# A change to a kernel

A Trainium2 kernel in raw Bass. Each change is traced through the code before it is run; then its result is given, and at the end why.

## The inputs

From the reference program:

~~~python
D_MODEL = 1024
BATCH = 1
SEQ = 256
DEPTH = 2
GRID_W = 64
CTX_LEN = 256
NORM_EPS = 1e-6
N_MOD = 6
MLA_HEADS = 8
MLA_NOPE = 64
MLA_ROPE = 32
MLA_V = 64
MLA_Q_LORA = 384
MLA_KV_LORA = 256
ROPE_THETA = 10000.0
Q_BLOCK = 128
ML_HEADS = 4
ML_QK = 32
ML_V = 64
ML_CHUNK = 64
RW_HEADS = 4
RW_N = 64
RW_W_LORA = 64
RW_A_LORA = 64
RW_G_LORA = 128
RW_LN_EPS = 64e-5
N_EXPERTS = 64
TOP_K = 8
N_GROUPS = 8
TOPK_GROUPS = 4
D_EXPERT = 256
D_SHARED = 256
ROUTED_SCALE = 2.5
MOE_BLOCK = 128
MLA_WIDTH = MLA_HEADS * MLA_V
ML_WIDTH = ML_HEADS * ML_V
RW_WIDTH = RW_HEADS * RW_N
N_BRANCHES = 3
MLA_IN = MLA_Q_LORA + MLA_KV_LORA + MLA_ROPE
ML_IN = 2 * ML_HEADS * ML_QK + 2 * ML_WIDTH + 4 * ML_HEADS
RW_IN = 3 * RW_WIDTH + 2 * RW_W_LORA + 2 * RW_A_LORA + RW_G_LORA
GATE_IN = N_BRANCHES * D_MODEL
D_IN = MLA_IN + ML_IN + RW_IN + GATE_IN
IN_SPLIT_IDX = (MLA_IN, MLA_IN + ML_IN, MLA_IN + ML_IN + RW_IN)
MLA_SPLIT_IDX = (MLA_Q_LORA, MLA_Q_LORA + MLA_KV_LORA)
~~~

The reference program's inputs, by name, type and shape:

~~~text
x: float32 [1, 256, 1024]
c: float32 [1, 1024]
ctx: float32 [1, 256, 1024]
c_ctx: float32 [1024]
w_mod: float32 [2, 1024, 6144]
b_mod: float32 [2, 6144]
g_mix: float32 [2, 1024]
g_ffn: float32 [2, 1024]
w_in: float32 [2, 1024, 5680]
g_cq: float32 [2, 384]
w_uq: float32 [2, 384, 768]
g_ckv: float32 [2, 256]
w_uk: float32 [2, 256, 512]
w_uv: float32 [2, 256, 512]
ml_b_i: float32 [2, 2, 4]
ml_b_f: float32 [2, 2, 4]
ml_g_norm: float32 [2, 256]
rw_mu: float32 [2, 1152]
rw_w0: float32 [2, 2, 256]
rw_w2: float32 [2, 2, 64, 256]
rw_a0: float32 [2, 2, 256]
rw_a2: float32 [2, 2, 64, 256]
rw_g2: float32 [2, 128, 256]
rw_k_k: float32 [2, 256]
rw_k_a: float32 [2, 256]
rw_r_k: float32 [2, 4, 64]
rw_lnx_w: float32 [2, 256]
rw_lnx_b: float32 [2, 256]
w_br_mla: float32 [2, 512, 1024]
w_br_ml: float32 [2, 256, 1024]
w_br_rw: float32 [2, 256, 1024]
w_out: float32 [2, 1024, 1024]
w_router: float32 [2, 1024, 64]
router_bias: float32 [2, 64]
w_e_gate: float32 [2, 64, 1024, 256]
w_e_up: float32 [2, 64, 1024, 256]
w_e_down: float32 [2, 64, 256, 1024]
w_s_gate: float32 [2, 1024, 256]
w_s_up: float32 [2, 1024, 256]
w_s_down: float32 [2, 256, 1024]
g_final: float32 [1024]
~~~

## The kernel

This version passes the check below. Parts that the changes do not touch are left out, as marked.

~~~python
from contextlib import ExitStack
import numpy as np
import concourse.bass as bass
from concourse import mybir
ALU = mybir.AluOpType
ACT = mybir.ActivationFunctionType
F32 = mybir.dt.float32
I32 = mybir.dt.int32
AX_X = mybir.AxisListType.X
P = 128
L = 2
D = 1024
KD = D // P
TC = 256
TX = 256
T = TC + TX
TT = T // P
EPS = 1e-6
HEADS, NOPE, ROPE, DV = 8, 64, 32, 64
# ... lines 20 to 26 left out
E, TOPK, NG, TOPG = 64, 8, 8, 4
FE = 256
ROUTED_SCALE = 2.5
BLK = 64
NOV = 64
TOKENS = (T, TX)
BIG = 1e30
ROUND = 12582912.0
# ... lines 35 to 70 stand in the diff
CH_MLA, CH_UQ, CH_ML, CH_RW, CH_MERGE, CH_OUT = 12, 14, 15, 17, 20, 28
N_CH = 30
CH_COLS = [CHUNK] * 12 + [4096, 4096, 3072, 4096, 3072, 4096, 4096, 1024] + [4096] * 10
MOD_FIRST = 4
_late = [[(l, j) for j in range(MOD_FIRST, N_MOD_CH)] + [(l + 1, j) for j in range(MOD_FIRST) if l + 1 < L] for l in range(L)]
MOD_AT = [[v[n * len(v) // 4:(n + 1) * len(v) // 4] for n in range(4)] for v in _late]
ORDER_OF_USE = [[(l, j) for j in range(0 if l == 0 else MOD_FIRST, N_CH) if not MOD_FIRST <= j < N_MOD_CH] for l in range(L)]
for _l in range(L):
# ... lines 79 to 106 left out
class Chain:
    def __init__(self, eng, sem):
        self.eng, self.sem, self.n = eng, sem, 0
    def add(self, ins):
        self.n += 1
        ins.then_inc(self.sem, 1)
    def settle(self):
        self.eng.wait_ge(self.sem, self.n)
    def link(self, ins):
        self.add(ins)
        self.settle()
def bcast(ap, axis, n):
    a = ap.unsqueeze(axis)
    shape = list(a.shape)
    shape[axis] = n
    return a.broadcast_to(shape)
def build(nc, xin, consts, smalls, wsm, wst, wexp, out):
    es = ExitStack()
    with es:
        def sb(name, shape, dt=F32):
            return es.enter_context(nc.sbuf_tensor(name, shape, dt))
        def sem(name):
            return es.enter_context(nc.semaphore(name))
        def signals(stage, **per_layer):
            return {n: sem(f"{stage}_{n}") for n in per_layer}, per_layer
        R = sb("resid", [P, KD, T])
        H = sb("normed", [P, KD, T])
        BR = sb("branches", [P, KD, T])
# ... lines 135 to 138 left out
        MOD = sb("modv", [P, 48, 2])
# ... lines 140 to 142 left out
        A = sb("arena", [P, ARENA])
        ps = [es.enter_context(nc.psum_tensor(f"bank{i}", [P, 512], F32)) for i in range(8)]
# ... lines 145 to 152 left out
        def cn(name, n, o=0):
            return CT[:, CN[name] + o:CN[name] + o + n]
        def sm(name, j=0, n=1):
            return S_[:, SM[name] + j:SM[name] + j + n]
        ident, ones, bd = cn("ident", P), cn("ones", P), cn("bd", P)
        def arena(at, *shape):
            n = int(np.prod(shape))
            v = A[:, at:at + n]
            if len(shape) == 2:
                v = v.rearrange("p (a b) -> p a b", b=shape[1])
            if len(shape) == 3:
                v = v.rearrange("p (a b c) -> p a b c", b=shape[1], c=shape[2])
            return v
# ... lines 166 to 169 left out
        consts_in, x_moved = sem("consts_in"), sem("x_in_and_out")
        smalls_in = sem("smalls_in")
        chunk_in = [sem(f"chunk_in{j}") for j in range(RING)]
        flipped, flip_copied = sem("flipped"), sem("flip_copied")
        cond_ready = sem("cond_ready")
        mod_mm, mod_row, mod_turned = sem("mod_mm"), sem("mod_row"), sem("mod_turned")
        NORM = dict(sq=KD, mm=1, rs=1, n=KD, h=2 * KD)
        norm = {n: sem(f"norm_{n}") for n in NORM}
        def nth(w, l):
            return {"mix": 2 * l, "ffn": 2 * l + 1, "fin": 2 * L}[w]
# ... lines 180 to 197 stand in the diff
            for k in range(KD):
                nc.vector.tensor_tensor(H[:, k, c0:], R[:, k, c0:], RS[:, c0:], ALU.mult).then_inc(norm["n"], 1)
        def norm_act_modulate(act, l, w, c0):
            v, shift = (0, 0) if w == "mix" else (1, 24)
            for k in range(KD):
                act.wait_ge(norm["n"], nth(w, l) * NORM["n"] + k + 1)
                for half in range(2):
                    if half * TC < c0:
                        continue
                    part = H[:, k, half * TC:(half + 1) * TC]
                    nc.scalar.activation(part, part, ACT.Identity, scale=AMX[:, v, k, half:half + 1],
                                                          bias=MOD[:, shift + k, half:half + 1]).then_inc(norm["h"], 1)
        def project(pe, bank, weights, j0, n, c0=0):
# ... lines 211 to 224 left out
        def mod_copy(act, l, j, row, bank):
            act.wait_ge(mod_mm, MOD_CHUNKS.index((l, j)) + 1)
            nc.scalar.activation(row[0:98, :], ps[bank][0:98, :], ACT.Copy).then_inc(mod_row, 1)
# ... lines 228 to 257 left out
        def mla_pe(pe, l):
            q0 = queries_from(l)
            def latent(j):
# ... lines 261 to 266 left out
                for k in range(KD):
                    if j == 0:
                        pe.wait_ge(norm["h"], nth("mix", l) * NORM["h"] + 2 * k + 2)
# ... lines 270 to 287 left out
            for j in range(16):
# ... lines 289 to 306 left out
                if j == 0:
                    pe.wait_ge(mla["kr"], l * MLA["kr"] + 1)
                    nc.tensor.matmul(ps[5][64:128, :], cn("dup", 64)[0:64, :], KP[0:64, :], start=True, stop=True).then_inc(mla["kr"], 1)
            pe.wait_ge(mla["kr"], l * MLA["kr"] + 3)
            pe.wait_ge(mla["kve"], l * MLA["kve"] + 8)
            units = units_mla(l)
# ... lines 313 to 347 left out
        def mla_act(act, ch, l):
# ... lines 349 to 354 left out
            def root(g, n):
# ... lines 356 to 358 left out
                nc.scalar.activation(RSL[:, g, c0:], RSL[:, g, c0:], ACT.Exp, scale=-0.5).then_inc(mla["rs"], 1)
# ... lines 360 to 365 left out
            nc.scalar.activation(kT[64:128, :, :], bcast(ps[5][64:128, :], 1, HEADS), ACT.Copy).then_inc(mla["kr"], 1)
# ... lines 367 to 377 left out
            units = units_mla(l)
# ... lines 379 to 385 left out
            for u in range(U):
# ... lines 387 to 390 left out
                nc.scalar.activation(Pb[:, u % 4, 0:nk * P], ps[SCORE_BANK[u % 4]][:, 0:nk * P], ACT.Exp,
                                     bias=st_nm[:, u:u + 1], accum_out=st_sum[:, u:u + 1]).then_inc(mla["ex"], 1)
# ... lines 393 to 396 left out
        def mla_dve(dve, ch, l):
# ... lines 398 to 406 left out
            nc.vector.tensor_tensor(KP[0:64, :], ps[5][0:64, :], cn("cs", T)[0:64, :], ALU.mult).then_inc(mla["kr"], 1)
            for j in range(3, 5):
                scaled(j)
            for h in range(HEADS):
                dve.wait_ge(mla["p"], l * MLA["p"] + h + 1)
                ch.add(nc.vector.tensor_scalar(qT[0:64, h, q0:], ps[h % 5][0:64, q0:], ATT_SCALE, None, ALU.mult))
                nc.vector.scalar_tensor_tensor(qT[64:128, h, q0:], ps[h % 5][64:128, q0:], ATT_SCALE,
                                               cn("cs", T)[64:128, q0:], ALU.mult, ALU.mult).then_inc(mla["qe"], 1)
            units = units_mla(l)
# ... lines 416 to 421 left out
            def pair_out(j):
                c0 = units[0][1] * P
                dve.wait_ge(mla["o"], l * MLA["o"] + per * (j + 1))
                nc.vector.tensor_copy(BR[:, j, c0:], ps[j % 2][:, c0:]).then_inc(mla["oe"], 1)
# ... lines 426 to 471 left out
        def ml_pe(pe, l):
# ... lines 473 to 496 left out
            def stabiliser(u):
                if u >= 2:
                    pe.wait_ge(ml["mbs"], l * ML["mbs"] + u - 1)
                nc.tensor.matmul(ps[MB_BANK[u % 2]][:, t0 * P:], cn("sel", P, u * P), RT[:, 1, t0 * P:], start=True, stop=True).then_inc(ml["mb"], 1)
# ... lines 501 to 546 left out
        def ml_act(act, ch, l):
# ... lines 548 to 551 left out
            nc.scalar.activation(g1[0:64, :], g1[0:64, :], ACT.Ln, bias=1.0).then_inc(ml["ln"], 1)
# ... lines 553 to 740 left out
        def rw_pe(pe, l):
# ... lines 742 to 755 left out
            for d in range(2):
                hd_ = slice(64 * d, 64 * d + 64)
                mods = late_mod(l, d)
                def rows(i):
# ... lines 760 to 776 left out
                for pr in PAIRS:
# ... lines 778 to 787 left out
                    for g in range(4):
                        if pr and g >= 2:
                            pe.wait_ge(rw["msk"], l * RW["msk"] + 8 * d + g - 1)
                        src = (beta if g < 2 else kappa)[pr]
# ... lines 792 to 879 left out
        def rw_act(act, ch, l):
            for j in range(9):
# ... lines 882 to 886 left out
                half = first_half(l, j)
# ... lines 888 to 898 left out
            for d in range(2):
                mods = late_mod(l, d)
                for pr in PAIRS:
# ... lines 902 to 904 left out
                    nc.scalar.activation(aa[pr], ps[2 * pr + 1][:, :], ACT.Sigmoid, bias=sm("a0", 2 * d + pr)).then_inc(rw["sg"], 1)
# ... lines 906 to 909 left out
                for pr in PAIRS:
                    act.wait_ge(rw["gc"], l * RW["gc"] + 2 * d + pr + 1)
                    nc.scalar.activation(ex1[pr], Gp[pr], ACT.Exp, scale=-DEC).then_inc(rw["ex"], 1)
                    nc.scalar.activation(ex2[pr], Gc[pr], ACT.Exp, scale=DEC).then_inc(rw["ex"], 1)
                    nc.scalar.activation(ex3[pr], Gc[pr], ACT.Exp, scale=-DEC).then_inc(rw["ex"], 1)
# ... lines 915 to 925 left out
                for i, c in enumerate(ORDER[d]):
                    act.wait_ge(rw["step"], of_step(l, d, i, "rh", 0))
                    nc.scalar.activation(RH[0][:, i % 2, :], ps[RH_BANK[0]][:, 0:64], ACT.Copy, scale=-1.0).then_inc(rw["step0"], 1)
                    act.wait_ge(rw["step"], of_step(l, d, i, "uu", 0))
                    nc.scalar.activation(UU[0][:, i % 2, :], ps[UU_BANK[0]][:, 0:64], ACT.Copy).then_inc(rw["step0"], 1)
                    if i < NC - 1:
                        act.wait_ge(rw["step"], of_step(l, d, i, "sn", 0))
                        pl = c * C + (C - 1 if d == 0 else 0)
                        nc.scalar.activation(ST[0][:, (i + 1) % 2, :], ps[SN_BANK[0]][:, 0:64], ACT.Copy, scale=ex3[0][:, pl:pl + 1]).then_inc(rw["step0"], 1)
# ... lines 935 to 937 left out
            for pr in range(2):
                act.wait_ge(rw["ys"], l * RW["ys"] + pr + 1)
                ch.link(nc.scalar.activation(sq_[pr][:, c0:], ps[4 + pr][:, c0:], ACT.Ln, scale=1.0 / RN, bias=cn("eps", 1, 1)))
                nc.scalar.activation(sq_[pr][:, c0:], sq_[pr][:, c0:], ACT.Exp, scale=-0.5).then_inc(rw["yr"], 1)
        def rw_dve(dve, ch, l):
# ... lines 943 to 948 left out
            for j in range(9):
                half = first_half(l, j)
# ... lines 951 to 953 left out
                if j:
                    dve.wait_ge(rw["sh"], l * RW["sh"] + j)
                ch.link(nc.vector.tensor_tensor(t, z[:, :, 0:256], z[:, :, 2:258], ALU.add))
                ch.link(nc.vector.tensor_scalar(t, t, hmu[:, j:j + 1], None, ALU.mult))
                nc.vector.scalar_tensor_tensor(seg(Zs[:, j, :])[:, half:, :], z[:, :, 1:257], omu[:, j:j + 1], t, ALU.mult, ALU.add).then_inc(rw["sh"], 1)
            dve.wait_ge(rw["sh"], l * RW["sh"] + 9)
# ... lines 960 to 973 left out
            for d in range(2):
                step = 1 if d == 0 else -1
                for pr in PAIRS:
# ... lines 977 to 979 left out
                    nc.vector.tensor_tensor(Gp[pr], Gc[pr], sgm[pr], ALU.subtract).then_inc(rw["gc"], 1)
# ... lines 981 to 997 left out
                def blocks(v, pr):
                    nc.vector.tensor_tensor(by_chunk(NL[pr]), MB[pr][:, :, 0:64], bcast(cn("lev", 64, 64 * v), 1, NC), ALU.mult).then_inc(rw["nl"], 1)
                for pr in PAIRS:
                    for g in range(4):
# ... lines 1002 to 1004 left out
                        nc.vector.tensor_tensor(dst, ps[SC_BANK[pr][g]][:, :].rearrange("p (c t) -> p c t", c=4)[:, :, 0:n],
                                                bcast(mask[:, 0:n], 1, 4), ALU.mult).then_inc(rw["msk"], 1)
# ... lines 1007 to 1009 left out
                for pr in PAIRS:
                    dve.wait_ge(rw["nl"], l * RW["nl"] + 12 * d + pr + 1)
                    nc.vector.tensor_tensor(by_chunk(X[pr]), bcast(cn("eye", 64), 1, NC), by_chunk(NL[pr]), ALU.subtract).then_inc(rw["xd"], 1)
                for pr in PAIRS:
                    dve.wait_ge(rw["zt"], l * RW["zt"] + 12 * d + pr + 1)
                    dve.wait_ge(rw["xd"], x_is(l, d, 0, pr))
                    nc.vector.tensor_tensor(by_chunk(XT[pr]), bcast(cn("eye", 64), 1, NC), by_chunk(ps[4 + pr][:, :]), ALU.subtract).then_inc(rw["xd"], 1)
                    blocks(1, pr)
                for v in range(1, 6):
# ... lines 1019 to 1022 left out
                    for pr in PAIRS:
                        dve.wait_ge(rw["xd"], xt_is(l, d, v - 1, pr))
                        dve.wait_ge(rw["xu"], l * RW["xu"] + 10 * d + 2 * v + pr - 1)
                        if v < 5:
                            nc.vector.tensor_tensor(XT[pr], XT[pr], ps[2 + pr][:, :], ALU.subtract).then_inc(rw["xd"], 1)
                        dve.wait_ge(rw["xd"], x_is(l, d, v - 1, pr))
                        nc.vector.tensor_tensor(X[pr], X[pr], ps[pr][:, :], ALU.subtract).then_inc(rw["xd"], 1)
# ... lines 1030 to 1058 left out
            for pr in range(2):
# ... lines 1060 to 1064 left out
                nc.vector.tensor_tensor(BR[:, 6 + pr, c0:], YA[:, pr, c0:], ps[6 + pr][:, c0:], ALU.mult).then_inc(rw["out"], 1)
# ... lines 1066 to 1068 left out
        mg, MG = signals("mg", g=24, b=24, sg=24, m=24, o=8, r=8)
        BR_TILES = ((0, 4), (4, 6), (6, 8))
        def mg_pe(pe, l):
            c0 = 0 if l == 0 else TC
            for m in range(KD):
# ... lines 1074 to 1077 left out
                for i in range(3):
# ... lines 1079 to 1081 left out
                    if n >= 4:
                        pe.wait_ge(mg["m"], l * MG["m"] + n - 3)
# ... lines 1084 to 1086 left out
                    last.then_inc(mg["g"], 1)
# ... lines 1088 to 1090 left out
                    last.then_inc(mg["b"], 1)
            pe.wait_ge(mg["m"], l * MG["m"] + 24)
            for m in range(KD):
# ... lines 1094 to 1096 left out
                if m >= 4:
                    pe.wait_ge(mg["r"], l * MG["r"] + m - 3)
# ... lines 1099 to 1101 left out
                last.then_inc(mg["o"], 1)
        def mg_act(act, l):
            c0 = 0 if l == 0 else TC
            for n in range(24):
                act.wait_ge(mg["g"], l * MG["g"] + n + 1)
                if n == 0:
                    act.wait_ge(rw["out"], l * RW["out"] + 2)
                if n >= 2:
                    act.wait_ge(mg["m"], l * MG["m"] + n - 1)
                nc.scalar.activation(gate[:, n % 2, c0:], ps[2 * (n % 4)][:, c0:], ACT.Sigmoid).then_inc(mg["sg"], 1)
        def mg_dve(dve, ch, l):
            c0 = 0 if l == 0 else TC
            dve.wait_ge(rw["out"], l * RW["out"] + 2)
            for n in range(24):
                m, i = divmod(n, 3)
                dve.wait_ge(mg["sg"], l * MG["sg"] + n + 1)
                dve.wait_ge(mg["b"], l * MG["b"] + n + 1)
                br = ps[2 * (n % 4) + 1][:, c0:]
                if i == 0:
                    nc.vector.tensor_tensor(YM[:, m, c0:], br, gate[:, n % 2, c0:], ALU.mult).then_inc(mg["m"], 1)
                else:
                    if n >= 2:
                        dve.wait_ge(mg["m"], l * MG["m"] + n - 1)
                    ch.link(nc.vector.tensor_tensor(gprod[:, n % 2, c0:], br, gate[:, n % 2, c0:], ALU.mult))
                    dve.wait_ge(mg["m"], l * MG["m"] + n)
                    nc.vector.tensor_tensor(YM[:, m, c0:], YM[:, m, c0:], gprod[:, n % 2, c0:], ALU.add).then_inc(mg["m"], 1)
            for m in range(KD):
                dve.wait_ge(mg["o"], l * MG["o"] + m + 1)
                for half in range(c0 // TC, 2):
# ... lines 1131 to 1133 left out
                    if half == 1:
                        last.then_inc(mg["r"], 1)
# ... lines 1136 to 1143 left out
        r_pos, r_over, r_at, r_blk = (arena(5120 + 256 * i, TT, E) for i in range(4))
        r_j, r_h, r_spill = (arena(6144 + 256 * i, TT, E) for i in range(3))
        r_nov, r_incl, r_excl, r_cnt, r_few, r_key, r_beats, r_ties = (arena(6912 + 64 * i, E) for i in range(8))
        r_tab, r_row = arena(7424, 5, E), arena(7744, 5, E)
# ... lines 1148 to 1158 left out
        def ro_pe(pe, l):
            t0 = 0 if l == 0 else TC // P
            for k in range(KD):
                pe.wait_ge(norm["h"], nth("ffn", l) * NORM["h"] + (k + 1) * (2 if l == 0 else 1))
# ... lines 1163 to 1166 left out
            for n, t in enumerate(range(t0, TT)):
                for half in range(2):
                    if n >= 2:
                        pe.wait_ge(ro["hc"], l * RO["hc"] + 2 * (n - 2) + half + 1)
# ... lines 1171 to 1177 left out
                    nc.tensor.matmul(ps[2][:, t * E:(t + 1) * E], cn("before", P) if u == t else ones, r_sel[:, u, :],
                                     start=(u == t0), stop=(u == t))
# ... lines 1180 to 1185 left out
            nc.tensor.matmul(ps[1][:, E:2 * E], ones[0:E, :], r_beats[0:E, :], start=True, stop=True).then_inc(ro["ranked"], 1)
# ... lines 1187 to 1196 left out
            nc.tensor.matmul(ps[3][:, 7 * E:8 * E], ones[0:E, :], r_cnt[0:E, :], start=True, stop=True).then_inc(ro["ranked"], 1)
            shared_gate_up(pe, l, 1)
        def ro_act(act, l):
# ... lines 1200 to 1204 left out
            for n, t in enumerate(range(t0, TT)):
                for half in range(2):
                    act.wait_ge(ro["ht"], l * RO["ht"] + 2 * n + half + 1)
# ... lines 1208 to 1211 left out
        def ro_dve(dve, ch, l):
            t0 = 0 if l == 0 else TC // P
            n_t = TT - t0
# ... lines 1215 to 1233 left out
            def wide(v):
# ... lines 1235 to 1253 left out
            at = PLAN[l]
            U = len(at.all)
            col = slice(0, E)
            dve.wait_ge(ro["pos"], l * RO["pos"] + 1)
            ch.add(V.tensor_tensor(r_key[col, :], ps[3][col, 0:E], cn("pin", E, E * l)[col, :], ALU.max))
            ch.link(V.tensor_scalar(r_cnt[col, :], ps[1][col, 0:E], cn("pin_of", 1, l)[col, :], None, ALU.max))
            ch.add(V.tensor_tensor(r_beats[col, :], r_key[col, :], r_cnt[col, :], ALU.is_lt))
# ... lines 1261 to 1269 stand in the diff
                                       ALU.is_equal, ALU.mult))
            ch.link(V.scalar_tensor_tensor(r_ties[col, :], ps[1][col, E:2 * E], cn("rank_of", 1, l)[col, :], cn("count", E)[col, :], ALU.is_equal, ALU.mult))
            ch.link(V.tensor_reduce(r_n[col, 0:1], r_ties[col, :], AX_X, ALU.add))
# ... lines 1273 to 1305 stand in the diff
            for i, (t, k) in enumerate(chosen):
                ch.add(V.scalar_tensor_tensor(r_junk[:, i % 2, :], r_cs[:, t, :], float(k + 1), r_at[:, t, :], ALU.is_equal, ALU.mult,
                                              accum_out=r_dk[:, t, k:k + 1]))
                ch.settle()
            ch.link(V.tensor_scalar(r_u[:, t0:, :], r_dk[:, t0:, :], 1.0 / P, 0.5 / P - 0.5, ALU.mult, ALU.add))
            ch.link(V.tensor_scalar(r_u[:, t0:, :], r_u[:, t0:, :], ROUND, None, ALU.add))
            ch.link(V.tensor_scalar(r_u[:, t0:, :], r_u[:, t0:, :], ROUND, None, ALU.subtract))
            ch.link(V.scalar_tensor_tensor(r_p[:, t0:, :], r_u[:, t0:, :], -float(P), r_dk[:, t0:, :], ALU.mult, ALU.add))
            for i, (t, k) in enumerate(chosen):
# ... lines 1315 to 1339 left out
        def choice_weights(ch, l, part):
            t0 = 0 if l == 0 else TC // P
            V = nc.vector
            if part == 0:
# ... lines 1344 to 1348 left out
                ch.link(V.tensor_tensor(r_wt[:, t0:, :], r_wt[:, t0:, :], bcast(r_rec[:, t0:], 2, E), ALU.mult))
            else:
                chosen = [(t, k) for t in range(t0, TT) for k in range(TOPK)]
                for i, (t, k) in enumerate(chosen[(part - 1) * len(chosen) // 2:part * len(chosen) // 2]):
                    ch.link(V.scalar_tensor_tensor(r_junk[:, i % 2, :], r_cs[:, t, :], float(k + 1), r_wt[:, t, :], ALU.is_equal, ALU.mult,
                                                   accum_out=WK[:, t, k:k + 1]))
        SH = arena(0, 2 * T)
        XG = [arena(at, D) for at in (1024, 2048, 16384, 17408)]
        XT_ = arena(3072, 2, KD * P)
        SG, HDS, HDT = arena(5120, 2, 2 * P), arena(5632, 2, 2 * P), arena(14336, 2, 2 * P)
# ... lines 1359 to 1365 stand in the diff
        gu_in = [sem(f"gate_up_in{j}") for j in range(4)]
# ... lines 1367 to 1373 stand in the diff
        cb, CB = signals("combine", c=32, flip=8)
        def rest_of(eng, l):
            eng.wait_ge(ro["end"], l * RO["end"] + 2)
            return eng.value_load(BEYOND[0:1, 0:1], min_val=1, max_val=1 + NOV // 2)
        STEPS = {"pe": (("gate_up", 0), ("flip_left", 1), ("flip_right", 1), ("down_left", -1), ("down_right", -1), ("flip_hidden", 0)),
                 "act": (("sigmoid", 0), ("rows", 1), ("out", -1), ("hidden", 0)),
                 "dve": (("silu", 0), ("hidden", 0), ("rows", 1), ("out", -1))}
        COUNT, total = {}, {"pe": 0, "act": 0, "dve": 0}
        for _l in range(L):
# ... lines 1383 to 1398 left out
        def shared_gate_up(pe, l, m):
            c0 = tiles_of(l)[0] * P
            if m == 0:
                pe.wait_ge(sh["w"], l * SHN["w"] + 16)
# ... lines 1403 to 1408 left out
            last.then_inc(sh["gu"], 1)
        def px_sync(sp, l, before):
# ... lines 1411 to 1418 left out
            sp.wait_ge(mg["o"], l * MG["o"] + KD)
            sp.dma_start(GU_W[3], wexp[l, E, :, 0:GU_N]).then_inc(sh["w"], 16)
# ... lines 1421 to 1430 left out
            sp.wait_ge(sh["gu"], l * SHN["gu"] + 2)
            gate_up(chosen[3], 3, gu_in[3])
            sp.wait_ge(sh["hid"], l * SHN["hid"] + 4)
            down(chosen[3], 3, dn_in[3])
            for last_use, kind, p in at.loads:
                e = sp.value_load(EJI[0:1, p:p + 1], min_val=0, max_val=E)
                if kind == "gate_up":
                    sp.wait_ge(un["pe"], after(l, "pe", "gate_up", last_use))
                    gate_up(e, p % 4, gu_in[p % 4])
                else:
                    sp.wait_ge(un["pe"], after(l, "pe", "down_right", last_use))
# ... lines 1442 to 1452 left out
            sp.wait_ge(un["pe"], after(l, "pe", "down_right", len(at.units) - 1))
            sp.dma_start(DN_W[0], wexp[l, E, :, GU_N:]).then_inc(sh["w"], 16)
            for s in range(4):
# ... lines 1456 to 1465 stand in the diff
            U = len(at.units)
            ids_of = IDX[:, 0:at.n, :]
            pool.wait_ge(ro["dk"], l * RO["dk"] + 1)
# ... lines 1469 to 1523 left out
        def px_pe(pe, l, before):
            tiles, at = tiles_of(l), PLAN[l]
            U = len(at.units)
# ... lines 1527 to 1534 stand in the diff
                        last = nc.tensor.transpose(ps[h][:, k * P:(k + 1) * P], XG[s][:, (4 * h + k) * P:(4 * h + k + 1) * P], ident)
                        if freed is not None and h == 0 and k == 0:
                            last.then_inc(freed, 1)
                    last.then_inc(done, 1)
            def gate_up(unit, s, wait_rows):
                for k in range(KD):
                    wait_rows(k)
                    for r0, r1, p in sides(unit):
# ... lines 1543 to 1552 left out
            def down(unit, s, h):
                for k in range(2):
                    for r0, r1, p in sides(unit):
                        wt = DN_W[p % 4].rearrange("p (k m) -> p k m", k=2)
                        last = nc.tensor.matmul(ps[5 + h][r0:r1, :], HDT[:, s, k * P + r0:k * P + r1],
                                                wt[:, k, h * 512:(h + 1) * 512], start=(k == 0), stop=(k == 1))
                return last
            def rows_in(u):
# ... lines 1561 to 1567 stand in the diff
                def wait_rows(k):
                    if k % 4 == 0:
                        eng = ("act", "dve")[k // 4]
# ... lines 1571 to 1577 stand in the diff
                    pe.wait_ge(un["act"], after(l, "act", "out", u - 1))
                    pe.wait_ge(un["dve"], after(l, "dve", "out", u - 1))
                for h in range(2):
                    down(at.units[u], u % 2, h).then_inc(un["pe"], 1)
            rows_in(0)
            for u in range(U):
# ... lines 1584 to 1586 left out
                if u:
                    rows_down(u - 1)
                pe.wait_ge(un["dve"], after(l, "dve", "hidden", u))
# ... lines 1590 to 1596 stand in the diff
                n = i + before if l else i
                pe.wait_ge(tl["x"], n * 16 + 16 * (l + 1))
                flip_rows(U % 4, tl["pe"])
# ... lines 1600 to 1602 left out
                gate_up(unit, s, lambda k: None).then_inc(tl["pe"], 1)
# ... lines 1604 to 1608 left out
                down(unit, s, 1).then_inc(tl["pe"], 1)
                pe.wait_ge(tl["act"], n * 4 + 4)
                pe.wait_ge(tl["dve"], n * 4 + 4)
            pe.wait_ge(sh["w"], l * SHN["w"] + 32)
# ... lines 1613 to 1616 left out
            for n, t in enumerate(tiles):
                pe.wait_ge(cb["c"], l * CB["c"] + TOPK * (n + 1))
                for m in range(KD):
                    last = nc.tensor.matmul(ps[m][:, t * P:(t + 1) * P], ACC[:, t, m * P:(m + 1) * P], ident, start=False, stop=(n == len(tiles) - 1))
                    if n == len(tiles) - 1:
                        last.then_inc(cb["flip"], 1)
            return rest + before if l else rest
        def px_act(act, l, before):
            at, c0 = PLAN[l], tiles_of(l)[0] * P
            U = len(at.units)
            for m in range(2):
                act.wait_ge(sh["gu"], l * SHN["gu"] + m + 1)
                nc.scalar.activation(sgl[:, m, c0:], ps[4 + m][:, c0:], ACT.Sigmoid).then_inc(sh["sig"], 1)
# ... lines 1630 to 1678 left out
        def px_dve(dve, ch, l, before):
# ... lines 1680 to 1690 left out
            for m in range(2):
                dve.wait_ge(sh["sig"], l * SHN["sig"] + m + 1)
                V.tensor_tensor(sgl[:, m, c0:], ps[4 + m][:, c0:], sgl[:, m, c0:], ALU.mult).then_inc(sh["hid"], 1)
                dve.wait_ge(sh["hid"], l * SHN["hid"] + 2 * m + 1)
                V.tensor_tensor(SH[:, m * T + c0:(m + 1) * T], ps[6 + m][:, c0:], sgl[:, m, c0:], ALU.mult).then_inc(sh["hid"], 1)
# ... lines 1696 to 1731 left out
            with dve.Fori(0, rest) as i:
# ... lines 1733 to 1738 left out
                hidden(s).then_inc(tl["dve"], 1)
                dve.wait_ge(tl["pe"], n * 5 + (2 * l + 7))
                dve.wait_ge(tl["pool"], n * 2 + (l + 1))
# ... lines 1742 to 1756 stand in the diff
            return rest + before if l else rest
        XS = arena(0, TT, D)
        OUT = arena(8192, TX // P, D)
        released = {CH_MLA: (mla["z"], MLA["z"], 4), CH_MLA + 1: (mla["p"], MLA["p"], 16), CH_UQ: (mla["p"], MLA["p"], 8),
                    CH_ML: (ml["z"], ML["z"], 5), CH_ML + 1: (ml["z"], ML["z"], 7),
                    CH_RW: (rw["z"], RW["z"], 4), CH_RW + 1: (rw["z"], RW["z"], 8), CH_RW + 2: (rw["z"], RW["z"], 9),
                    CH_OUT: (mg["o"], MG["o"], 4), CH_OUT + 1: (mg["o"], MG["o"], 8)}
        for m in range(KD):
            released[CH_MERGE + m] = (mg["b"], MG["b"], 3 * (m + 1))
# ... lines 1766 to 1776 left out
        def _(sp):
# ... lines 1778 to 1780 left out
            for l in range(L):
                if l:
                    sp.wait_ge(sh["res"], l * SHN["res"])
# ... lines 1784 to 1793 left out
        def _(pool):
# ... lines 1795 to 1798 left out
        def _(pe):
# ... lines 1800 to 1824 left out
            for k in range(KD):
                pe.wait_ge(norm["n"], nth("fin", 0) * KD + k + 1)
# ... lines 1827 to 1832 left out
        def _(act):
            ch = Chain(act, act_sem)
            act.wait_ge(consts_in, 16)
            nc.scalar.activation(COND[:, :, :], cn("cond", 16).rearrange("p (k c) -> p k c", c=2), ACT.Sigmoid).then_inc(cond_ready, 1)
            for k in range(0, KD, 2):
                act.wait_ge(flipped, k + 1)
                nc.scalar.activation(R[:, k, :], ps[k][:, :], ACT.Copy).then_inc(flip_copied, 1)
# ... lines 1840 to 1847 stand in the diff
                        mod_copy(act, 0, j, MROW[j], j)
                norm_act_rs(act, ch, l, "mix", 0)
                norm_act_modulate(act, l, "mix", 0)
                mla_act(act, ch, l)
# ... lines 1852 to 1865 stand in the diff
        def _(dve):
            ch = Chain(dve, dve_sem)
            dve.wait_ge(cond_ready, 1)
            nc.vector.tensor_tensor(COND[:, :, :], COND[:, :, :], cn("cond", 16).rearrange("p (k c) -> p k c", c=2), ALU.mult).then_inc(cond_ready, 1)
# ... lines 1870 to 1873 left out
            for l in range(L):
# ... lines 1875 to 1885 left out
            dve.wait_ge(norm["rs"], nth("fin", 0) + 1)
            for k in range(KD):
                nc.vector.scalar_tensor_tensor(H[:, k, TC:], R[:, k, TC:], cn("g_final", 1, k), RS[:, TC:], ALU.mult, ALU.mult).then_inc(norm["n"], 1)
# ... lines 1889 to 1891 left out
def constants(c, c_ctx, g_final, b_mod, g_mix, g_ffn):
    f = np.zeros((P, CN_N), np.float32)
    def put(name, v, r0=0):
# ... lines 1895 to 1906 left out
    half = ROPE // 2
# ... lines 1908 to 1910 left out
    for a in range(2):
        for b in range(2):
            rows = slice(a * 16 + b * 8, a * 16 + b * 8 + 8)
# ... lines 1914 to 1924 left out
    put("eps", np.tile(np.array([[EPS, RW_EPS]], np.float32), (P, 1)))
# ... lines 1926 to 1935 left out
    for l, at in enumerate(PLAN):
# ... lines 1937 to 1943 left out
def lay_out(q):
# ... lines 1945 to 1951 left out
    for l in range(L):
# ... lines 1953 to 1992 left out
        half = 2 * KD * FE
        gu = wexp[l, :, :, 0:half].reshape(E + 1, P, KD, 2, FE)
        for at, names in ((0, ("w_e_gate", "w_s_gate")), (1, ("w_e_up", "w_s_up"))):
# ... lines 1996 to 2012 left out
~~~

## The check

Each version is built for the chip and then run in the instruction-level simulator with its race detector on. The run must end, and the outputs must be finite and agree with the reference within bounds. A version can fail by a data race, a semaphore race, a deadlock, NaN or inf, wrong values, a read of memory that it has not written, or a refusal by the build. The simulator fills memory that was never written with NaN and refuses most reads of bytes that still belong to an earlier tile. The race detector takes semaphore waits and drains, with what follows from them, as order. Queue order serves between TensorE's matmuls and transposes, except in the row-tile case below; on another engine it does not order a compute instruction's write after an earlier compute instruction's read, whatever the distance. It also counts as data races, when nothing orders them, two engines on one PSUM bank and 32-partition quadrant, reads included; two matmuls from different row tiles of one tiling mode into one bank and quadrant; and two Pool instructions in which different Q7 cores both read or both write the same 16 partitions, the cores being counted from each operand's start partition. A wait on an engine's compute instruction covers its earlier compute instructions. Most reads of SBUF or PSUM bytes last written under another tensor's name are refused, padding included.

## Change 1, to the kernel above

~~~diff
--- before.py
+++ after.py
@@ -35,36 +35,36 @@
 NOBODY = 8192.0
 class Plan:
     def __init__(self, pinned, order):
-        units, blocks, wide, doubled, p = [], {p: [] for p in range(E)}, [], [], 0
+        units, p = [], 0
         for what in order:
             if what == "F":
-                blocks[p] += [(len(units), 0), (len(units), 1)]
-                units.append((p, p))
-                wide.append(p)
+                units.append([(0, P, p)])
                 p += 1
-                continue
-            if what == "P":
+            elif what == "P":
+                units.append([(0, 64, p), (64, P, p + 1)])
                 p += 2
+            elif what == "D":
+                units += [[(0, P, p)], [(0, 96, p + 1), (96, P, p)]]
+                p += 2
+            elif what == "T":
+                units += [[(0, 96, p), (96, P, p + 1)], [(0, 96, p + 2), (96, P, p + 1)]]
+                p += 3
             else:
-                doubled += [p - 2, p - 1]
-            blocks[p - 2].append((len(units), 0))
-            blocks[p - 1].append((len(units), 1))
-            units.append((p - 2, p - 1))
-        assert p == E and units[-1] == (E - 2, E - 1)
+                units.append([(0, 64, p - 2), (64, P, p - 1)])
+        assert p == E and units[-1] == [(0, 64, E - 2), (64, P, E - 1)]
         self.pinned, self.all, self.units = pinned, units, units[:-1]
         self.n = len(units) + NOV // 2 + 1
-        first = list(range(pinned))
-        for some in (doubled, wide, range(E)):
-            first += [q for q in some if q not in first]
-        self.by_rank, self.blocks = first, blocks
-        self.three = any(len(v) > 2 for v in blocks.values())
-        last_use = [max(n for n, unit in enumerate(units) if q in unit) for q in range(E)]
+        self.pieces = [[(P * n + r0, r1 - r0) for n, unit in enumerate(units) for r0, r1, q in unit if q == p] for p in range(E)]
+        assert all(len(v) <= 2 for v in self.pieces)
+        self.room = [sum(rows for _, rows in v) for v in self.pieces]
+        self.by_rank = list(range(pinned)) + sorted(range(pinned, E), key=lambda q: -self.room[q])
+        last_use = [max(n for n, unit in enumerate(units) if q in [x[2] for x in unit]) for q in range(E)]
         loads = [(last_use[q - 4] + late, last_use[q - 4], kind, q) for q in range(4, E - 2) for kind, late in (("gate_up", 0), ("down", 1.3))]
         self.loads = [x[1:] for x in sorted(loads, key=lambda x: x[0])]
     def table(self, q):
-        v = [P * unit + 64 * half for unit, half in self.blocks[q]]
-        return v[0] - P * len(self.all), (v + v[-1:])[1] - v[0], (v[2] - v[1] if len(v) > 2 else 0), len(v)
-PLAN = (Plan(0, "FFDP" * 2 + "FFP" * 4 + "P" + "FFP" * 5 + "P" + "FFP" * 4), Plan(4, "PPPDPD" + "P" * 28))
+        (row, rows), *more = self.pieces[q]
+        return row, rows, (more[0][0] - row - rows if more else 0), self.room[q]
+PLAN = (Plan(0, "DPFPT" + "DPPFPT" * 3 + "FPT" * 2 + "TFP"), Plan(4, "PPPSPS" + "P" * 28))
 NBLK = max(at.n for at in PLAN)
 RING, CHUNK = 4, 4096
 N_MOD_CH = 12
@@ -180,18 +180,26 @@
         act_sem, dve_sem = sem("act_chain"), sem("dve_chain")
         def wait_chunk(pe, l, j):
             pe.wait_ge(chunk_in[slot(l, j)], 16 * (len(slot_before(l, j)) + 1))
-        SQ, RS = arena(0, KD, T), arena(4096, T)
+        SQ, RS = arena(6160, KD, T), arena(4096, T)
+        def norm_bank(l, w):
+            return 0 if w == "fin" or (w == "mix" and l) else 7
         def norm_act_square(act, l, w, c0):
             for k in range(KD):
+                if w == "ffn":
+                    act.wait_ge(mg["r"], l * MG["r"] + k + 1)
+                elif w == "fin":
+                    act.wait_ge(sh["res"], (L - 1) * SHN["res"] + k + 1)
+                elif l:
+                    act.wait_ge(sh["res"], (l - 1) * SHN["res"] + k + 1)
                 nc.scalar.activation(SQ[:, k, c0:], R[:, k, c0:], ACT.Square).then_inc(norm["sq"], 1)
         def norm_pe(pe, l, w, c0):
             for k in range(KD):
                 pe.wait_ge(norm["sq"], nth(w, l) * NORM["sq"] + k + 1)
-                last = nc.tensor.matmul(ps[7][:, c0:], ones, SQ[:, k, c0:], start=(k == 0), stop=(k == KD - 1))
+                last = nc.tensor.matmul(ps[norm_bank(l, w)][:, c0:], ones, SQ[:, k, c0:], start=(k == 0), stop=(k == KD - 1))
             last.then_inc(norm["mm"], 1)
         def norm_act_rs(act, ch, l, w, c0):
             act.wait_ge(norm["mm"], nth(w, l) * NORM["mm"] + 1)
-            ch.link(nc.scalar.activation(RS[:, c0:], ps[7][:, c0:], ACT.Ln, scale=1.0 / D, bias=cn("eps", 1)))
+            ch.link(nc.scalar.activation(RS[:, c0:], ps[norm_bank(l, w)][:, c0:], ACT.Ln, scale=1.0 / D, bias=cn("eps", 1)))
             nc.scalar.activation(RS[:, c0:], RS[:, c0:], ACT.Exp, scale=-0.5).then_inc(norm["rs"], 1)
         def norm_dve(dve, l, w, c0):
             dve.wait_ge(norm["rs"], nth(w, l) * NORM["rs"] + 1)
@@ -1261,9 +1269,7 @@
             ch.link(V.tensor_tensor(r_ties[col, :], r_key[col, :], r_cnt[col, :], ALU.is_equal))
             ch.link(V.tensor_tensor(r_ties[col, :], r_ties[col, :], cn("before", E)[col, :], ALU.mult))
             V.tensor_tensor(r_beats[col, :], r_beats[col, :], r_ties[col, :], ALU.add).then_inc(ro["rk"], 1)
-            ch.link(V.tensor_scalar(r_pos[:, t0:, :], ps[2][:, t0 * E:TT * E].rearrange("p (t e) -> p t e", e=E), float(P * U), None, ALU.add))
-            ch.link(V.tensor_scalar(r_j[:, t0:, :], r_pos[:, t0:, :], 1.0 / BLK, 0.5 / BLK - 0.5 - P * U / BLK, ALU.mult, ALU.add))
-            ch.link(V.tensor_scalar(r_j[:, t0:, :], r_j[:, t0:, :], ROUND, None, ALU.add))
+            ch.link(V.tensor_copy(r_pos[:, t0:, :], ps[2][:, t0 * E:TT * E].rearrange("p (t e) -> p t e", e=E)))
             dve.wait_ge(ro["ranked"], l * RO["ranked"] + 1)
             for n in range(4):
                 ch.add(V.tensor_scalar(r_tab[col, n, :], ps[1][col, E:2 * E], cn("rank_of", 1, l)[col, :], cn("table", 1, 4 * l + n)[col, :],
@@ -1273,33 +1279,32 @@
             dve.wait_ge(ro["rk"], l * RO["rk"] + 1)
             V.tensor_scalar(r_tab[col, 4, :], ident[col, 0:E], r_n[col, 0:1], None, ALU.mult).then_inc(ro["rk"], 1)
             ch.add(V.tensor_copy(r_incl, ps[3][:, 0:E]))
-            ch.link(V.tensor_scalar(r_j[:, t0:, :], r_j[:, t0:, :], ROUND, None, ALU.subtract))
-            ch.link(V.scalar_tensor_tensor(r_at[:, t0:, :], r_j[:, t0:, :], -float(BLK), r_pos[:, t0:, :], ALU.mult, ALU.add))
             dve.wait_ge(ro["ranked"], l * RO["ranked"] + 2)
             ch.link(V.tensor_copy(r_row[:, :, :], ps[1][:, 2 * E:7 * E].rearrange("p (a b) -> p a b", b=E)))
-            first, second, third, blocks = (r_row[:, n, :] for n in range(4))
+            first, split, jump, room = (r_row[:, n, :] for n in range(4))
             dve.wait_ge(ro["rk"], l * RO["rk"] + 2)
             V.tensor_copy(EJI[:, 0:E], r_row[:, 4, :]).then_inc(ro["end"], 1)
-            ch.add(V.scalar_tensor_tensor(r_blk[:, t0:, :], r_j[:, t0:, :], 1.0, bcast(second, 1, n_t), ALU.is_ge, ALU.mult))
-            ch.link(V.tensor_scalar(r_nov, r_incl, 1.0 / BLK, 0.5 - 0.5 / BLK, ALU.mult, ALU.add))
-            ch.add(V.tensor_tensor(r_blk[:, t0:, :], r_blk[:, t0:, :], bcast(first, 1, n_t), ALU.add))
+            ch.add(V.tensor_tensor(r_blk[:, t0:, :], r_pos[:, t0:, :], bcast(split, 1, n_t), ALU.is_ge))
+            ch.add(V.tensor_tensor(r_spill[:, t0:, :], r_pos[:, t0:, :], bcast(room, 1, n_t), ALU.subtract))
+            ch.link(V.tensor_tensor(r_nov, r_incl, room, ALU.subtract))
+            ch.add(V.tensor_tensor(r_blk[:, t0:, :], r_blk[:, t0:, :], bcast(jump, 1, n_t), ALU.mult))
+            ch.add(V.tensor_scalar(r_j[:, t0:, :], r_spill[:, t0:, :], 1.0 / BLK, 0.5 / BLK - 0.5, ALU.mult, ALU.add))
+            ch.link(V.tensor_scalar(r_nov, r_nov, 1.0 / BLK, 0.5 - 0.5 / BLK, ALU.mult, ALU.add))
+            ch.add(V.tensor_tensor(r_at[:, t0:, :], r_pos[:, t0:, :], bcast(first, 1, n_t), ALU.add))
+            ch.add(V.tensor_scalar(r_j[:, t0:, :], r_j[:, t0:, :], ROUND, None, ALU.add))
             ch.link(V.tensor_scalar(r_nov, r_nov, ROUND, None, ALU.add))
-            if at.three:
-                ch.add(V.scalar_tensor_tensor(r_h[:, t0:, :], r_j[:, t0:, :], 2.0, bcast(third, 1, n_t), ALU.is_ge, ALU.mult))
-            ch.link(V.tensor_scalar(r_nov, r_nov, ROUND, None, ALU.subtract))
-            if at.three:
-                ch.add(V.tensor_tensor(r_blk[:, t0:, :], r_blk[:, t0:, :], r_h[:, t0:, :], ALU.add))
-            ch.link(V.tensor_tensor(r_nov, r_nov, blocks, ALU.subtract))
-            ch.add(V.tensor_tensor(r_over[:, t0:, :], r_j[:, t0:, :], bcast(blocks, 1, n_t), ALU.is_ge))
-            ch.link(V.tensor_scalar(r_nov, r_nov, 0.0, None, ALU.max))
             ch.add(V.tensor_tensor(r_at[:, t0:, :], r_at[:, t0:, :], r_blk[:, t0:, :], ALU.add))
+            ch.add(V.tensor_scalar(r_j[:, t0:, :], r_j[:, t0:, :], ROUND, None, ALU.subtract))
+            ch.link(V.tensor_scalar(r_nov, r_nov, ROUND, 0.0, ALU.subtract, ALU.max))
+            ch.add(V.tensor_scalar(r_over[:, t0:, :], r_spill[:, t0:, :], 0.0, None, ALU.is_ge))
+            ch.add(V.scalar_tensor_tensor(r_spill[:, t0:, :], r_j[:, t0:, :], -float(BLK), r_spill[:, t0:, :], ALU.mult, ALU.add))
             ch.link(V.tensor_tensor_scan(out=r_incl, data0=ones[:, 0:E], data1=r_nov, initial=0.0, op0=ALU.mult, op1=ALU.add))
-            ch.link(V.tensor_tensor(r_excl, r_incl, r_nov, ALU.subtract))
-            ch.link(V.tensor_tensor(r_excl, r_excl, blocks, ALU.subtract))
-            ch.link(V.tensor_tensor(r_spill[:, t0:, :], r_j[:, t0:, :], bcast(r_excl, 1, n_t), ALU.add))
-            ch.link(V.tensor_scalar(r_h[:, t0:, :], r_spill[:, t0:, :], NOV / 2, 64.0 - P * NOV / 2, ALU.is_ge, ALU.mult))
-            ch.link(V.scalar_tensor_tensor(r_spill[:, t0:, :], r_spill[:, t0:, :], float(P), r_h[:, t0:, :], ALU.mult, ALU.add))
-            ch.link(V.tensor_tensor(r_spill[:, t0:, :], r_spill[:, t0:, :], r_blk[:, t0:, :], ALU.subtract))
+            ch.add(V.tensor_tensor(r_spill[:, t0:, :], r_spill[:, t0:, :], r_at[:, t0:, :], ALU.subtract))
+            ch.link(V.scalar_tensor_tensor(r_excl, r_incl, float(U), r_nov, ALU.add, ALU.subtract))
+            ch.link(V.tensor_tensor(r_j[:, t0:, :], r_j[:, t0:, :], bcast(r_excl, 1, n_t), ALU.add))
+            ch.add(V.tensor_scalar(r_h[:, t0:, :], r_j[:, t0:, :], NOV / 2 + U, 64.0 - P * NOV / 2, ALU.is_ge, ALU.mult))
+            ch.link(V.scalar_tensor_tensor(r_spill[:, t0:, :], r_j[:, t0:, :], float(P), r_spill[:, t0:, :], ALU.mult, ALU.add))
+            ch.link(V.tensor_tensor(r_spill[:, t0:, :], r_spill[:, t0:, :], r_h[:, t0:, :], ALU.add))
             ch.link(V.tensor_tensor(r_spill[:, t0:, :], r_spill[:, t0:, :], r_over[:, t0:, :], ALU.mult))
             ch.link(V.tensor_tensor(r_at[:, t0:, :], r_at[:, t0:, :], r_spill[:, t0:, :], ALU.add))
             chosen = [(t, k) for t in range(t0, TT) for k in range(TOPK)]
@@ -1359,7 +1364,8 @@
         YB = [arena(at, D) for at in (6144, 7168, 12288, 13312)]
         sgl = arena(11264, 2, T)
         ACC = arena(12288, TT, D)
-        GB = arena(1024, 2, 4, D)
+        GB = [arena(1024, 4, D), arena(5120, 4, D), BR[:, :, :].rearrange("p k t -> p (k t)").rearrange("p (k d) -> p k d", k=4)]
+        GB_USES = [len([j for j in range(2 * TT) if j % 3 == b]) for b in range(3)]
         GU_W = [W[:, i * CHUNK:(i + 1) * CHUNK] for i in range(3)] + [BR[:, :, :].rearrange("p k t -> p (k t)")]
         DN_W = [W[:, 3 * CHUNK:3 * CHUNK + 2 * D], W[:, 3 * CHUNK + 2 * D:4 * CHUNK], arena(8192, 2 * D), arena(8192 + 2048, 2 * D)]
         GU_N = 2 * KD * FE
@@ -1367,7 +1373,7 @@
         dn_in = [sem(f"down_in{j}") for j in range(4)]
         x_got = [sem(f"rows_in{j}") for j in range(4)]
         y_out = [sem(f"rows_out{j}") for j in range(4)]
-        g_got = [sem(f"combine_in{j}") for j in range(2)]
+        g_got = [sem(f"combine_in{j}") for j in range(3)]
         un = {n: sem(f"unit_{n}") for n in ("pe", "act", "dve")}
         tl = {n: sem(f"rest_{n}") for n in ("pe", "act", "dve", "gu_in", "dn_in", "pool", "x", "y")}
         sh, SHN = signals("shared", w=32, gu=2, sig=2, hid=4, res=8)
@@ -1456,10 +1462,10 @@
                 sp.wait_ge(y_out[s], 16 * uses(l, s))
             sp.wait_ge(tl["pool"], (rest + before if l else rest) * 2 + (l + 1))
             for j in range(2 * len(tiles)):
-                if j >= 2:
-                    sp.wait_ge(cb["c"], l * CB["c"] + 4 * (j - 1))
+                if j >= 3:
+                    sp.wait_ge(cb["c"], l * CB["c"] + 4 * (j - 2))
                 src = yrows[l][(j // 2) * P * TOPK:(j // 2 + 1) * P * TOPK, :].rearrange("(p k) d -> p k d", k=TOPK)
-                sp.dma_start(GB[:, j % 2, :, :], src[:, (j % 2) * 4:(j % 2) * 4 + 4, :]).then_inc(g_got[j % 2], 16)
+                sp.dma_start(GB[j % 3], src[:, (j % 2) * 4:(j % 2) * 4 + 4, :]).then_inc(g_got[j % 3], 16)
             return rest + before if l else rest
         def px_pool(pool, l, before):
             tiles, at = tiles_of(l), PLAN[l]
@@ -1527,8 +1533,7 @@
             c0 = tiles[0] * P
             pe.wait_ge(sh["hid"], l * SHN["hid"] + 4)
             def sides(unit):
-                left, right = unit
-                return [(0, P, left)] if left == right else [(0, 64, left), (64, P, right)]
+                return [(r, r + 32, p) for r0, r1, p in unit for r in range(r0, r1, 32)] if any(r1 - r0 == 96 for r0, r1, _ in unit) else unit
             def flip_rows(s, done, freed=None):
                 for h in range(2):
                     for k in range(4):
@@ -1561,7 +1566,7 @@
                 pe.wait_ge(x_got[u % 4], 16 * (uses_past(l, u % 4) + u // 4 + 1))
                 flip_rows(u % 4, un["pe"], tl["pe"] if u == U - 1 else None)
             def rows_through(u):
-                for _, _, p in sides(at.units[u]):
+                for _, _, p in at.units[u]:
                     pe.wait_ge(gu_in[p % 4], 16 * (loads_past(l, p % 4) + p // 4 + 1))
                 if u >= 2:
                     pe.wait_ge(un["dve"], after(l, "dve", "hidden", u - 2))
@@ -1571,7 +1576,7 @@
                         pe.wait_ge(un[eng], after(l, eng, "rows", u))
                 gate_up(at.units[u], u % 2, wait_rows).then_inc(un["pe"], 1)
             def rows_down(u):
-                for _, _, p in sides(at.units[u]):
+                for _, _, p in at.units[u]:
                     pe.wait_ge(dn_in[p % 4], 16 * (loads_past(l, p % 4) + p // 4 + 1))
                 pe.wait_ge(un["act"], after(l, "act", "hidden", u))
                 if u:
@@ -1590,7 +1595,7 @@
                 flip_hidden(u % 2, un["pe"], tl["pe"] if u == U - 1 else None)
             rows_down(U - 1)
             rest = rest_of(pe, l)
-            s, unit = U % 2, (2, 3)
+            s, unit = U % 2, at.all[-1]
             pe.wait_ge(un["act"], after(l, "act", "out", U - 1))
             pe.wait_ge(un["dve"], after(l, "dve", "out", U - 1))
             with pe.Fori(0, rest) as i:
@@ -1742,15 +1747,15 @@
                 copy_out(U % 4).then_inc(tl["dve"], 1)
             for j in range(2 * len(tiles)):
                 t = tiles[j // 2]
-                past = 4 if l else 0
-                dve.wait_ge(g_got[j % 2], 16 * (past + j // 2 + 1))
+                past = GB_USES[j % 3] if l else 0
+                dve.wait_ge(g_got[j % 3], 16 * (past + j // 3 + 1))
                 for k in range(4):
                     wk = WK[:, t, (j % 2) * 4 + k:(j % 2) * 4 + k + 1]
                     if k == 0 and j % 2 == 0:
-                        V.tensor_scalar(ACC[:, t, :], GB[:, 0, k, :], wk, None, ALU.mult).then_inc(cb["c"], 1)
+                        V.tensor_scalar(ACC[:, t, :], GB[j % 3][:, k, :], wk, None, ALU.mult).then_inc(cb["c"], 1)
                     else:
                         dve.wait_ge(cb["c"], l * CB["c"] + j * 4 + k)
-                        V.scalar_tensor_tensor(ACC[:, t, :], GB[:, j % 2, k, :], wk, ACC[:, t, :], ALU.mult, ALU.add).then_inc(cb["c"], 1)
+                        V.scalar_tensor_tensor(ACC[:, t, :], GB[j % 3][:, k, :], wk, ACC[:, t, :], ALU.mult, ALU.add).then_inc(cb["c"], 1)
             for m in range(KD):
                 dve.wait_ge(cb["flip"], l * CB["flip"] + m + 1)
                 add_to_residual(m, c0).then_inc(sh["res"], 1)
@@ -1840,8 +1845,6 @@
             act.wait_ge(flip_copied, KD)
             done = 0
             for l in range(L):
-                if l:
-                    act.wait_ge(sh["res"], l * SHN["res"])
                 norm_act_square(act, l, "mix", 0)
                 if l == 0:
                     for j in range(MOD_FIRST):
@@ -1852,14 +1855,12 @@
                 ml_act(act, ch, l)
                 rw_act(act, ch, l)
                 mg_act(act, l)
-                act.wait_ge(mg["r"], l * MG["r"] + KD)
                 c0 = 0 if l == 0 else TC
                 norm_act_square(act, l, "ffn", c0)
                 norm_act_rs(act, ch, l, "ffn", c0)
                 norm_act_modulate(act, l, "ffn", c0)
                 ro_act(act, l)
                 done = px_act(act, l, done)
-            act.wait_ge(sh["res"], L * SHN["res"])
             norm_act_square(act, 0, "fin", TC)
             norm_act_rs(act, ch, 0, "fin", TC)
         @block.vector
~~~

### Trace

1. Hunks in order.
 - `Plan`: units become lists of `(r0, r1, p)`; pieces, room, `by_rank`, `last_use`, the table and both order strings change.
 - Norm: `SQ` moves from arena 0 to 6160, `norm_bank` picks bank 0 or 7, and the square waits per k on `mg["r"]` or `sh["res"]`.
 - Router: `r_pos`, `r_j`, `r_blk`, `r_at`, `r_spill`, `r_over`, `r_nov`, `r_excl` and `r_h` are computed anew on VectorE.
 - Combine: `GB` has three buffers, the third over `BR`, with three `g_got` semaphores.
 - PE: `sides` cuts into 32-row parts, and the tail unit is `at.all[-1]`.
 - ACT: two whole-phase `sh["res"]` waits and one `mg["r"]` wait are removed.

2. Does the layer 0 order reach 64 experts? "DPFPT" gives 2+2+1+2+3 = 10, "DPPFPT" gives 12 three times for 46, "FPT" twice gives 58, and "TFP" gives 64. Units are 7 + 24 + 8 + 4 = 43, the last being P with (62, 63), so the assert holds. Layer 1: six letters give 8 experts and 6 units, then 28 more, which makes 34 units. `S` reuses p-2 and p-1, so each has two pieces. In D, expert p has 128 rows plus rows 96 to 127 of the next unit: room 160. In T, the middle expert has 32 + 32. No expert exceeds two pieces.

3. Can the weight loads deadlock? Slot is `p % 4`, and a unit touches experts within a window of two (`(0,96,p+2)`, `(96,P,p+1)`). A load of q waits for `last_use[q-4]`, which is an earlier unit. A down load with last use L sits behind gate_up loads waiting for unit L+1 at most. PE issues gate_up(L+1) before the downs of unit L+1, and its own gate_up loads have keys of at most L, so they sit earlier. The printed loops show no cycle.

4. Are the 32-row sides legal? In `down`, the output is `ps[5 + h][r0:r1, :]` with r0 in 0, 32, 64, 96, and K stays 128. These are column tiles of one row tile. The Trainium skill states that a start flag clears a bank's `has_written` bits (not its data) over the written quadrants only, so each 32-row group keeps its own sum. A 64-row unit has no 96 piece and stays as before. The tail unit gives 62 % 4 = 2 and 63 % 4 = 3, the same slots as (2, 3).

5. Combine counts. Layer 0 has j = 0..7: uses are {0,3,6}, {1,4,7}, {2,5}, so `GB_USES` is 3, 3, 2. At j = 3, SP waits for `4 * (j - 2)` = 4, which is all four reads of j = 0; at j = 7 it waits for 20, the end of j = 4. DVE waits for `16 * (past + j // 3 + 1)`, right at j = 0, 4 and 7. `GB[2]` covers 4096 floats of `BR`, its whole width. Its last weight reader is the tail gate_up on PE; SP waits for the final `tl["pool"]` count before any gather. The pool lines are left out, but DVE's tail wait on `tl["pe"]` shows the chain.

6. Norm banks. For the layer 1 mix, square k = 0 waits for `sh["res"]` 1, so the DVE read of bank 0 is over before PE starts there. The final norm uses (L-1)*8 + k + 1, the same logic. For ffn, PE may open bank 7 after `mg["r"]` 1; the output banks of `mg_pe` are left out, so this cannot be settled. The neighbours of `SQ` at 6160..10256 in the merge phase, and the early down loads to arena 8192, are also partly unseen. `OUT` at 8192 overlaps `SQ`, but its writers presumably follow the `norm["n"]` wait of PE, which follows the final sum.

7. Router, VectorE chain. `ch.add` increments without waiting; `ch.link` settles. Group 1: `r_blk` from `r_pos`, `r_spill` from `r_pos`, link `r_nov`; only settled inputs are read. Group 2: `r_blk` times jump, `r_j` from `r_spill`, link `r_nov`; operands differ between instructions. Group 3: `r_at`, `r_j`, link `r_nov`; clean. Group 4: `r_at` plus `r_blk`, `r_j` minus ROUND, link `r_nov`; clean.

8. Group 5 begins with
 `ch.add(V.tensor_scalar(r_over[:, t0:, :], r_spill[:, t0:, :], 0.0, None, ALU.is_ge))`
 and directly after it
 `ch.add(V.scalar_tensor_tensor(r_spill[:, t0:, :], r_j[:, t0:, :], -float(BLK), r_spill[:, t0:, :], ALU.mult, ALU.add))`.
 The first reads `r_spill`, and the second writes the same bytes (layer 0: all 256 floats per partition). Is there a wait between them? `Chain.add` does only `self.n += 1` and `then_inc`. The next `settle` is in the scan's link, after the write has been issued. The read by `r_over` belongs to another instruction.

9. Does queue order excuse it? The check says that outside TensorE queue order does not order a write after an earlier read, whatever the distance. The last settle, on `r_nov` with `ROUND, 0.0`, comes before the read of `r_over` and cannot cover it. The arenas do coincide: both name `r_spill`, 6144 + 512. The old code gave no such pair: `r_over` read `r_j`, and nothing wrote `r_j` afterwards. `mg_dve` likewise waits on `mg["m"]` before rewriting `gprod`.

10. The rest of the router. After the scan's link: `r_spill` minus `r_at`, link `r_excl`, link `r_j`, then `r_h` and `r_spill` both read settled `r_j`, and each later line is linked. For values: rank 130 in a room of 128 gives spill 2 and r_j 0, so the row is 128*(excl) + 2, and subtracting then adding `r_at` restores it. The arithmetic holds.

11. Weighing: the unordered pair in step 8 lies on the path of layer 0 and occurs on every schedule. The unseen arena and bank-7 neighbours of step 6 would also be races. Deadlock, build refusal and wrong values found no support. The forecast is a data race on `r_spill` between two neighbouring VectorE instructions.

Verdict before the run: it fails with a data race (chance of passing: 8 in 100).

### Result

The version passed the check.

## Why change 1 passed

A near version failed with a data race:

~~~text
PsumBankConflict: PSUM bank conflict (core 0): DVE READ(bank7) and the earlier PE WRITE(bank7) both use PSUM bank 7, partitions 0-31, and nothing orders them: the earlier instruction is PE instruction #4941 and engine DVE is only synchronized with PE instructions through #4939.
Prior Instruction I-11281 :  PE Matmult wait:S[norm_sq]>=18 out=[dt.float32@bank7_set:[[512, 128], [1, 512]]] in=[dt.float32@arena_set+6672:[[18464, 128], [1, 512]], dt.float32@consts_set+128:[[4103, 128], [1, 128]]] start_tensor_calc=False stop_tensor_calc=False tile_size=(128, 128) tile_position=(0, 0) 
[cut]
~~~

From that version to this one:

~~~diff
--- before.py
+++ after.py
@@ -182,4 +182,6 @@
             pe.wait_ge(chunk_in[slot(l, j)], 16 * (len(slot_before(l, j)) + 1))
         SQ, RS = arena(6160, KD, T), arena(4096, T)
+        def norm_bank(l, w):
+            return 0 if w == "fin" or (w == "mix" and l) else 7
         def norm_act_square(act, l, w, c0):
             for k in range(KD):
@@ -194,9 +196,9 @@
             for k in range(KD):
                 pe.wait_ge(norm["sq"], nth(w, l) * NORM["sq"] + k + 1)
-                last = nc.tensor.matmul(ps[7][:, c0:], ones, SQ[:, k, c0:], start=(k == 0), stop=(k == KD - 1))
+                last = nc.tensor.matmul(ps[norm_bank(l, w)][:, c0:], ones, SQ[:, k, c0:], start=(k == 0), stop=(k == KD - 1))
             last.then_inc(norm["mm"], 1)
         def norm_act_rs(act, ch, l, w, c0):
             act.wait_ge(norm["mm"], nth(w, l) * NORM["mm"] + 1)
-            ch.link(nc.scalar.activation(RS[:, c0:], ps[7][:, c0:], ACT.Ln, scale=1.0 / D, bias=cn("eps", 1)))
+            ch.link(nc.scalar.activation(RS[:, c0:], ps[norm_bank(l, w)][:, c0:], ACT.Ln, scale=1.0 / D, bias=cn("eps", 1)))
             nc.scalar.activation(RS[:, c0:], RS[:, c0:], ACT.Exp, scale=-0.5).then_inc(norm["rs"], 1)
         def norm_dve(dve, l, w, c0):
~~~

The easiest place to break is the layer 1 mix norm. Its whole-phase wait `act.wait_ge(sh["res"], l * SHN["res"])` is gone, so the first square may start after one residual addition, while DVE may still have to read the later banks that the combine flips wrote.

The near version summed the norm in `ps[7]`. Its message names a PE Matmult waiting for `S[norm_sq]>=18`, which is 2 * 8 + 1 + 1: layer 1 mix, k = 1. The input `arena_set+6672` is 6160 + 512, the same k. The DVE read of bank 7 is likely `add_to_residual` for m = 7; its body is left out and the message does not print the read.

This version writes `ps[norm_bank(l, w)]`, which is bank 0 there. Square k = 0 waits for `sh["res"]` at k + 1 = 1, the addition for m = 0, so that read of bank 0 ends before the first norm matmul. The final norm has the same pattern. The deciding rule, that PE and DVE must be ordered on one PSUM bank and quadrant, stands in the Trainium skill's PSUM page and in the message. PE and DVE accessing one bank and quadrant at the same time is a real fault on trn2; different quadrants of one bank do not collide.

The trace in hindsight. Step 11 went wrong. It made a certain failure of the pair from steps 8 and 9: `r_over` reading `r_spill`, followed by the in-place `scalar_tensor_tensor` on `r_spill` with only `ch.add` between them. Steps 8 and 9 read the missing wait correctly, and the stated check rule would flag the pair; the detector passed the version with the pair in it. The printed text does not say why, and no run isolates it. What the trace could not support was "on every schedule" as a forecast of what the detector reports. The pass does not show the pair safe on a chip.

Step 6 closed the decisive place correctly: bank 0 with `sh["res"]` at 1. It never asked what bank 7 would have done there, although `cb["flip"]` per m and the `sh["res"]` wait per k show the overlap. It also let `OUT` over `SQ` rest on "presumably". Step 11 then named only the unseen arena and bank-7 neighbours beside the `r_spill` pair, and left the layer 1 mix norm out. The counts of steps 2 and 5 recount correctly.

To carry over. When a whole-phase wait is split into per-tile waits, check for each PSUM bank the new early writer uses that the first such wait already covers that bank's last reader on the other engine.
